# A change to a kernel

A Trainium2 kernel in raw Bass. Each change is traced through the code before it is run; then its result is given, and at the end why.

## The inputs

From the reference program:

~~~python
D_MODEL = 1024
BATCH = 1
SEQ = 256
DEPTH = 1
HEAD_DIM = 64
N_HEADS_MIX = D_MODEL // HEAD_DIM
N_FOX = N_HEADS_MIX // 2
N_MOBA = N_HEADS_MIX - N_FOX
FOX_W = N_FOX * HEAD_DIM
MOBA_W = N_MOBA * HEAD_DIM
IN_COLS = 3 * FOX_W + N_FOX + 3 * MOBA_W
FOX_Q_BLOCK = 128
MOBA_BLOCK = 256
MOBA_TOPK = 3
MOBA_Q_CHUNK = 16
N_BUCKETS = 32
MAX_DISTANCE = 128
N_MEM = 256
N_CROSS_HEADS = 4
CROSS_HEAD_DIM = D_MODEL // N_CROSS_HEADS
N_EXPERTS = 32
TOP_K = 4
D_EXPERT = D_MODEL
SWIGLU_LIMIT = 7.0
SWIGLU_ALPHA = 1.702
EXPERT_BLOCK = 128
DEEPNORM_ALPHA = (2 * DEPTH) ** 0.25
DEEPNORM_BETA = (8 * DEPTH) ** -0.25
LN_EPS = 1e-5
kernel_name = "fox_moba_hymba_deepnorm_moe"
_drawn_inputs = setup_inputs
def setup_inputs(seed: int = 0) -> dict:
    key = jax.random.key(seed)
    ks = jax.random.split(key, 24)
    D, L, F, E = D_MODEL, DEPTH, D_EXPERT, N_EXPERTS
    beta = DEEPNORM_BETA
    def nrm(k, shape, scale):
        return jax.random.normal(k, shape, jnp.float32) * scale
    col_scale = jnp.concatenate([
        jnp.ones((2 * FOX_W,), jnp.float32), jnp.full((FOX_W,), beta, jnp.float32),
        jnp.ones((N_FOX + 2 * MOBA_W,), jnp.float32), jnp.full((MOBA_W,), beta, jnp.float32)])
    return {
        "x": nrm(ks[0], (BATCH, SEQ, D), 1.0),
        "mem": nrm(ks[1], (BATCH, N_MEM, D), 1.0),
        "w_in": nrm(ks[2], (L, D, IN_COLS), D ** -0.5) * col_scale,
        "b_forget": 3.0 + nrm(ks[3], (L, N_FOX), 1.0),
        "w_mix_out": nrm(ks[4], (L, D, D), beta * D ** -0.5),
        "rel_bias": nrm(ks[5], (N_BUCKETS, N_MOBA), 0.5),
        "ln1_g": 1.0 + nrm(ks[6], (L, D), 0.02),
        "ln1_b": nrm(ks[7], (L, D), 0.02),
        "w_cq": nrm(ks[8], (L, D, D), D ** -0.5),
        "w_ck": nrm(ks[9], (L, D, D), D ** -0.5),
        "w_cv": nrm(ks[10], (L, D, D), beta * D ** -0.5),
        "w_co": nrm(ks[11], (L, D, D), beta * D ** -0.5),
        "ln2_g": 1.0 + nrm(ks[12], (L, D), 0.02),
        "ln2_b": nrm(ks[13], (L, D), 0.02),
        "w_router": nrm(ks[14], (L, D, E), D ** -0.5),
        "b_router": nrm(ks[15], (L, E), 0.01),
        "w_gate_up": nrm(ks[16], (L, E, D, 2 * F), beta * D ** -0.5),
        "b_gate_up": nrm(ks[17], (L, E, 2 * F), 0.01),
        "w_down": nrm(ks[18], (L, E, F, D), beta * F ** -0.5),
        "b_down": nrm(ks[19], (L, E, D), 0.01),
        "ln3_g": 1.0 + nrm(ks[20], (L, D), 0.02),
        "ln3_b": nrm(ks[21], (L, D), 0.02),
    }
def setup_inputs(seed=0):
    import zlib
    import numpy as np
    out = dict(_drawn_inputs(seed))
    spreads = {}
    factors = {'rel_bias': 2.713,
     'b_router': 20.811,
     'b_gate_up': 26.391,
     'b_down': 8.0,
     'ln3_g': 8.725,
     'ln3_b': 8.12}
    for name, (base, spread) in spreads.items():
        noise = np.random.default_rng([zlib.crc32(name.encode()), seed]).standard_normal(out[name].shape)
        drawn = base * np.exp(spread * noise) if base else spread * noise
        out[name] = __import__('jax').numpy.asarray(drawn.astype(out[name].dtype))
    for name, factor in factors.items():
        out[name] = (out[name] * factor).astype(out[name].dtype)
    return out
~~~

## The kernel

This version passes the check below. Parts that the changes do not touch are left out, as marked.

~~~python
import math
from contextlib import ExitStack
import numpy as np
import concourse.bass as bass
from concourse import mybir
P = 128
D = 1024
T = 256
TT = T // P
KD = D // P
HD = 64
NFOX = 8
# ... lines 13 to 15 left out
NMEM = 256
NCH = 4
CHD = D // NCH
NE = 32
F = D
TOPK = 4
# ... lines 22 to 26 left out
HALF = 512
CAP = 64
# ... lines 29 to 31 left out
MAXX = (T * TOPK) // CAP
NSTEP = NE + MAXX + 2
C_ID = 0
# ... lines 35 to 41 left out
C_IO64 = C_T5 + 3 * P
C_IO32 = C_IO64 + CAP
C_EID = C_IO32 + NE
C_BLK = C_EID + 1
# ... lines 46 to 53 stand in the diff
def t5_bucket(n):
    exact = NBUCKETS // 2
# ... lines 56 to 59 left out
def constants():
# ... lines 61 to 77 left out
    c[:, C_IO64:C_IO64 + CAP] = np.arange(1, CAP + 1)
    c[:, C_IO32:C_IO32 + NE] = np.arange(NE)
    c[:, C_EID] = i % NE
    c[:, C_BLK] = CAP * (i // NE + 1)
    c[:, C_EPS] = EPS
    c[:, C_STK:C_STK + NE] = (i[:, None] % NE) == np.arange(NE)[None, :]
# ... lines 84 to 94 stand in the diff
    order += [("kf", 0), ("kf", 1)] + [("mT", j) for j in range(4)]
    order += [("vf", 0), ("vf", 1), ("cT", 0)]
# ... lines 97 to 119 left out
def hybrid_layer(nc, x, mem, w_in, b_forget, w_mix_out, rel_bias, ln1_g, ln1_b, w_cq, w_ck, w_cv, w_co,
# ... lines 121 to 125 left out
    AX = mybir.AxisListType.X
    JOB = prefix_jobs()
    NJOB = len(JOB)
    ctx = ExitStack()
    with ctx:
        ctx.enter_context(nc.allow_non_contiguous_dma("rows of weights, skewed and broadcast rows"))
        def sb(name, shape, dt=f32):
            return ctx.enter_context(nc.sbuf_tensor(name, shape, dt))
        def sem(name):
            return ctx.enter_context(nc.semaphore(name))
        ring = sb("ring", [P, CH, 2048])
        K = sb("K", [P, NCONST])
        x_nat = sb("x_nat", [P, TT, D])
        reg_a = sb("reg_a", [P, 2048])
        reg_b = sb("reg_b", [P, KD, T])
        reg_c = sb("reg_c", [P, KD, T])
        reg_q = sb("reg_q", [P, 4096])
        reg_k = sb("reg_k", [P, 2048])
        reg_v = sb("reg_v", [P, TT, D])
        kcT = sb("kcT", [P, KD, NMEM])
        vc = sb("vc", [P, 2, D])
        L = sb("L", [P, 4, 512])
        PT = sb("PT", [P, 2, 512])
        NCt = sb("NCt", [P, 2, 3 * P])
# ... lines 150 to 159 left out
        mv = sb("mv", [P, 3, TT, 2])
        rstd = sb("rstd", [P, 3, TT, 2])
        wr = sb("wr", [P, KD, NE])
        brow = sb("brow", [P, NE])
        lg = sb("lg", [P, TT, NE])
        top = sb("top", [P, TT, 8])
        topi = sb("topi", [P, TT, 8], u32)
# ... lines 167 to 172 stand in the diff
        GT = sb("GT", [P, TT, NSTEP])
        SEL = sb("SEL", [P, NSTEP])
# ... lines 175 to 177 left out
        lng = reg_q[:, 2048:3072]
        lnb = reg_q[:, 3072:4096]
        t5row = L[0:NMOBA, 0, 0:3 * P]
        after = L[:, :, :].rearrange("p a b -> p (a b)")
        rep = after[:, 0:384].rearrange("p (j t q) -> p j t q", j=2, t=TT)
        repT = after[0:NQ, 384:896].rearrange("p (j t) -> p j t", j=2)
        S = after[:, 896:1152].rearrange("p (t c) -> p t c", t=TT)
        Sg = after[:, 1152:1408].rearrange("p (t c) -> p t c", t=TT)
        SgT = after[:, 1408:1664]
        bsel = after[:, 1664:1792].rearrange("p (i c) -> p i c", i=2)
        fz = PT[0:NFOX, :, :].rearrange("p a b -> p (a b)").rearrange("p (i t) -> p i t", i=4)
        t5t = reg_a[:, :].rearrange("p (h s) -> p h s", h=NMOBA)
        t5rev = t5t[:, :, ::-1]
        mem_nat = reg_a[:, :].rearrange("p (t d) -> p t d", t=2)
        x2 = mem_nat
# ... lines 193 to 200 stand in the diff
        oT = reg_b
        ysb = vc[:, 1, :]
        Xg = reg_k[:, 0:1024]
        gbuf = reg_k[:, 1024:1536]
        ubuf = reg_k[:, 1536:2048]
# ... lines 206 to 208 left out
        x1 = reg_v
        ident = K[:, C_ID:C_ID + P]
        bank = [ctx.enter_context(nc.psum_tensor(f"bank{b}", [P, HALF], f32)) for b in range(8)]
        gate_ps, up_ps, xy_ps, tr_ps = bank[0], bank[1], bank[2], bank[3]
        acc = [[bank[4], bank[5]], [bank[6], bank[7]]]
# ... lines 214 to 224 left out
        ln_in = [sem(f"ln{i}_in") for i in range(3)]
# ... lines 226 to 230 left out
        group_in = [sem(f"group_in{s}") for s in range(GSLOTS)]
        zeroed = sem("zeroed")
# ... lines 233 to 243 left out
        var_ready = sem("var_ready")
        std_ready = sem("std_ready")
        xhat_ready = sem("xhat_ready")
        gained = sem("gained")
        ln_out = sem("ln_out")
        ntop_ready = sem("ntop_ready")
        gexp_ready = sem("gexp_ready")
        mask_ready = sem("mask_ready")
# ... lines 252 to 257 left out
        chunk_in = [sem(f"chunk_in{c}") for c in range(CH)]
        chunks_used = sem("chunks_used")
        s_ready = sem("s_ready")
# ... lines 261 to 267 left out
        g_ready, sig_ready, gs_ready, h_ready = sem("g_ready"), sem("sig_ready"), sem("gs_ready"), sem("h_ready")
        hT_done, hT_sb = sem("hT_done"), sem("hT_sb")
# ... lines 270 to 275 stand in the diff
            if n >= 8:
                eng.wait_ge(evacuated[n % 8], n // 8)
        def wait_filled(eng, name):
            n = JOB[name]
            eng.wait_ge(filled[n % 8], n // 8 + 1)
        def wait_evacuated(eng, name):
            n = JOB[name]
            eng.wait_ge(evacuated[n % 8], n // 8 + 1)
        def B(name):
            return bank[JOB[name] % 8]
        def fill(ins, name):
            ins.then_inc(filled[JOB[name] % 8], 1)
        def evac(ins, name):
            ins.then_inc(evacuated[JOB[name] % 8], 1)
# ... lines 290 to 292 left out
        def wait_group(eng, g):
            n = GROUPS.index(g)
            eng.wait_ge(group_in[n % GSLOTS], 16 * (n // GSLOTS + 1))
# ... lines 296 to 298 left out
        def group_source(g):
# ... lines 300 to 302 left out
            else:
                w = {"ck": w_ck, "cv": w_cv, "wo": w_mix_out, "cq": w_cq, "co": w_co}[g[:2]][0]
                w = w[:, int(g[2]) * HALF:(int(g[2]) + 1) * HALF]
            return w.rearrange("(k p) n -> p k n", p=P)
        def chunk_source(e, c):
            if c < GUC:
                w = w_gate_up[0][bass.ds(e, 1), c * P:(c + 1) * P, :]
                return w.rearrange("o p n -> (o p) n")
            w = w_down[0][bass.ds(e, 1), (c - GUC) * 2 * P:(c - GUC + 1) * 2 * P, :]
# ... lines 312 to 317 stand in the diff
            def load_small(g):
                if g == "qf":
                    sp.dma_start(K[:, 0:P], consts[:, 0:P]).then_inc(ident_in, 16)
                    for tt in range(TT):
                        sp.dma_start(x_nat[:, tt, :], x[0, tt * P:(tt + 1) * P, :]).then_inc(x_in, 16)
                    sp.dma_start(wf[:, :, :], w_in[0][:, 3 * FW:3 * FW + NFOX].rearrange("(k p) n -> p k n", p=P)).then_inc(wf_in, 16)
                    sp.dma_start(bf[:, :], b_forget[0].rearrange("(h o) -> h o", o=1)).then_inc(wf_in, 16)
                elif g == "kf":
                    sp.dma_start(K[:, P:NCONST], consts[:, P:NCONST]).then_inc(const_in, 16)
                    sp.wait_ge(rel_one, 1)
                    sp.dma_start(rel1[0:NBUCKETS, :], rel_bias).then_inc(rel_in, 16)
                elif g == "vf":
                    sp.dma_start(mem_nat, mem[0].rearrange("(t p) d -> p t d", p=P)).then_inc(mem_in, 16)
                elif g == "vm":
                    for i, v in enumerate((ln1_g, ln1_b, ln2_g, ln2_b)):
                        sp.dma_start(lncol[:, i, :], v[0].rearrange("(k p) -> p k", p=P)).then_inc(lncol_in, 16)
                    sp.dma_start(wr[:, :, :], w_router[0].rearrange("(k p) n -> p k n", p=P)).then_inc(router_in, 16)
                    sp.dma_start(brow[:, :], b_router.to_broadcast([P, NE])).then_inc(router_in, 16)
            for n, g in enumerate(GROUPS):
                load_small(g)
                if n >= GSLOTS:
                    wait_filled(sp, (GROUPS[n - GSLOTS], 1))
# ... lines 340 to 349 stand in the diff
                elif c == CH - 1:
                    sp.wait_ge(y_done, n)
# ... lines 352 to 358 stand in the diff
            sp.wait_ge(tables_ready, 1)
            pairs = sp.value_load(ctl[0:1, MAXX:MAXX + 1], min_val=0, max_val=MAXX // 2)
            with sp.If(pairs > 0):
                with sp.Fori(0, pairs * 2) as m:
                    e = sp.value_load(ctl[0:1, bass.ds(m, 1)], min_val=0, max_val=NE - 1)
                    for c in range(CH):
# ... lines 365 to 373 stand in the diff
            nc.gpsimd.memset(RK[:, :, :], 0.0)
            nc.gpsimd.memset(GT[:, :, :], 0.0)
            nc.gpsimd.memset(SEL[:, :], 0.0).then_inc(zeroed, 1)
            def normalise(h, wid):
                pool.wait_ge(rsum_ready, h + 1)
                for tt, (a, b) in enumerate(wid):
# ... lines 380 to 399 stand in the diff
            def chain(ins):
                steps[0] += 1
                ins.then_inc(act_step, 1)
                act.wait_ge(act_step, steps[0])
            def load_ln(i, g, b):
                act.dma_start(lng[:, :], g.to_broadcast([P, D])).then_inc(ln_in[i], 16)
                act.dma_start(lnb[:, :], b.to_broadcast([P, D])).then_inc(ln_in[i], 16)
# ... lines 407 to 418 left out
            nc.scalar.activation(fz[:, 3, :], fz[:, 2, :], ACT.Ln, bias=1.0).then_inc(fl_ready, 1)
# ... lines 420 to 428 left out
            act.dma_start(t5t, bass.AP(t5_dram.tensor, t5_dram.offset, [[1, P], [3 * P, NMOBA], [1, 2 * P]])).then_inc(t5_in, 16)
            copy(("vf", 0), reg_v[:, 0, 0:HALF])
            def evac_projection(g, j):
                if g == "qm":
                    copy_q((g, j), 4 + 2 * j, HD ** -0.5)
                elif (g, j) == ("vm", 0):
                    copy((g, j), reg_v[:, 0, HALF:D])
                elif g[:2] == "cv":
                    c = int(g[2]) * HALF
                    copy((g, j), vc[:, j, c:c + HALF])
                elif g[:2] == "cq" and j == 0:
                    i = 4 * int(g[2])
                    copy((g, j), qcT[:, i:i + 2, :], B((g, j))[:, :].rearrange("p (a t) -> p a t", a=2), CHD ** -0.5)
            def exps(h, wid, src=None):
                act.wait_ge(logits_max, h + 1)
                for tt, (a, b) in enumerate(wid):
                    s = L[:, h % 4, a:b] if src is None else src[:, a:b]
                    last = nc.scalar.activation(L[:, h % 4, a:b], s, ACT.Exp, bias=negmax[:, h, tt:tt + 1],
                                                accum_out=psums[:, h, tt:tt + 1])
# ... lines 448 to 454 stand in the diff
                    continue
                s = n[0]
# ... lines 457 to 471 left out
            def std(i, tt):
                act.wait_ge(var_ready, TT * i + tt + 1)
                nc.scalar.activation(rstd[:, i, tt, 0:1], mv[:, i, tt, 1:2], ACT.Sqrt,
                                     bias=K[:, C_EPS:C_EPS + 1]).then_inc(std_ready, 1)
            def xT_copy(tag, i, tt):
                name = (tag, tt, 0)
                wait_filled(act, name)
                for k in range(4):
                    last = nc.scalar.activation(reg_b[:, k, tt * P:(tt + 1) * P], B(name)[:, k * P:(k + 1) * P],
                                                ACT.Identity, scale=lncol[:, i, k:k + 1], bias=lncol[:, i + 1, k:k + 1])
                evac(last, name)
            act.wait_ge(lncol_in, 64)
# ... lines 484 to 490 stand in the diff
                if what == "p":
                    evac_projection(*n)
                    continue
                s = n[0]
                if s < NCH:
                    evac(exps(NH + s, [(0, 256), (256, 512)], B(("cqk", s))), ("cqk", s))
                if 0 <= s - 1 < NCH:
# ... lines 498 to 500 left out
                    copy(("cpt", h), PT[:, h % 2, :])
                if 0 <= s - 2 < NCH:
                    h = s - 2
                    copy(("co", h), ocT[:, 2 * h:2 * h + 2, :], B(("co", h))[:, :].rearrange("p (a t) -> p a t", a=2))
            act.wait_ge(ln_out, TT)
            load_ln(1, ln2_g, ln2_b)
            nc.scalar.activation(rstd[:, 1, 0, 1:2], K[:, C_EPS:C_EPS + 1], ACT.Sqrt)
            act.wait_ge(moe_zeroed, 1)
            act.dma_start(bgu[0:NE, :], b_gate_up[0]).then_inc(bgu_in, 16)
            act.dma_start(bdn[0:NE, :], b_down[0]).then_inc(bdn_in, 16)
            for tt in range(TT):
                std(1, tt)
                xT_copy("x2T", 2, tt)
            nc.scalar.activation(rstd[:, 1, 0, 0:1], K[:, C_EPS:C_EPS + 1], ACT.Exp)
            act.wait_ge(ntop_ready, 1)
            for tt in range(TT):
                last = nc.scalar.activation(E[:, tt, :], lg[:, tt, :], ACT.Exp, bias=ntop[:, tt:tt + 1])
# ... lines 518 to 523 stand in the diff
                                     ACT.Copy).then_inc((xg0_sb, xg1_sb)[half], 1)
            def evac_xgT(half, m):
                act.wait_ge((xgTa_done, xgTb_done)[half], m)
                nc.scalar.activation(xgT[:, 4 * half:4 * half + 4, :],
# ... lines 528 to 533 left out
            def pair(p, first=False):
                for i in range(2):
                    act.wait_ge(g_ready, p * 2 + (i + 1))
                    nc.scalar.activation(sig, gbuf, ACT.Sigmoid, scale=SW_ALPHA).then_inc(sig_ready, 1)
                    if i == 0:
                        act.wait_ge(sgT_done, p + 1)
                        if not first:
                            act.wait_ge(scattered, p)
                        nc.scalar.activation(SgT[:, :], tr_ps[:, 0:T], ACT.Copy).then_inc(sgT_sb, 1)
# ... lines 543 to 546 left out
                    nc.scalar.activation(hT, tr_ps[:, :], ACT.Copy).then_inc(hT_sb, 1)
# ... lines 548 to 550 left out
            pair(0, first=True)
            with act.Fori(1, NE // 2) as p:
                pair(p)
            act.wait_ge(tables_ready, 1)
            extra = act.value_load(ctl[0:1, MAXX:MAXX + 1], min_val=0, max_val=MAXX // 2)
# ... lines 556 to 563 stand in the diff
            def chain(ins):
                steps[0] += 1
                ins.then_inc(dve_step, 1)
                dve.wait_ge(dve_step, steps[0])
            def copy(name, dst, src=None):
                wait_filled(dve, name)
                evac(nc.vector.tensor_copy(dst, B(name)[:, :] if src is None else src), name)
# ... lines 571 to 581 left out
            nc.vector.scalar_tensor_tensor(out=fz[:, 1, :], in0=fz[:, 0, :], scalar=-1.0, in1=fz[:, 0, :],
                                           op0=ALU.mult, op1=ALU.max).then_inc(fz_ready, 1)
# ... lines 584 to 587 left out
            dve.wait_ge(zeroed, 1)
# ... lines 589 to 598 left out
            def evac_projection(g, j):
                if g == "km":
                    copy((g, j), kT[:, 4 + 2 * j:6 + 2 * j, :], two((g, j)))
                elif (g, j) == ("vm", 1):
                    copy((g, j), reg_v[:, 1, HALF:D])
                elif g[:2] == "ck":
                    i = 4 * int(g[2]) + 2 * j
                    copy((g, j), kcT[:, i:i + 2, :], two((g, j)))
                elif g[:2] == "cq" and j == 1:
                    i = 4 * int(g[2]) + 2
                    wait_filled(dve, (g, j))
                    evac(nc.vector.tensor_scalar(qcT[:, i:i + 2, :], two((g, j)), CHD ** -0.5, None, ALU.mult), (g, j))
# ... lines 611 to 615 left out
            for what, *item in MIXER:
# ... lines 617 to 622 left out
                if h < NH:
# ... lines 624 to 643 left out
                    for tt, (a, b) in enumerate([(0, P), (P, 3 * P)]):
                        last = nc.vector.tensor_reduce(out=negmax[:, h, tt:tt + 1], in_=L[:, h % 4, a:b], op=ALU.max,
                                                       axis=AX, negate=True)
                    last.then_inc(logits_max, 1)
            def residual(i, src, dst, groups, tag):
                for tt in range(TT):
                    for half in range(2):
                        name = (groups[half], tt)
                        wait_filled(dve, name)
                        cols = slice(half * HALF, (half + 1) * HALF)
# ... lines 654 to 658 left out
                    nc.vector.bn_aggr(mv[:, i, tt, :], stats[:, i, tt, :, :].rearrange("p a b -> p (a b)")).then_inc(var_ready, 1)
                    dve.wait_ge(var_ready, TT * i + tt + 1)
                    dve.wait_ge(std_ready, TT * i + tt + 1)
                    chain(nc.vector.reciprocal(rstd[:, i, tt, 1:2], rstd[:, i, tt, 0:1]))
                    for half in range(2):
                        cols = slice(half * HALF, (half + 1) * HALF)
                        nc.vector.tensor_scalar(dst[:, tt, cols], dst[:, tt, cols], mv[:, i, tt, 0:1], rstd[:, i, tt, 1:2],
                                                ALU.subtract, ALU.mult).then_inc(xhat_ready, 1)
                dve.wait_ge(lncol_in, 64)
                for tt in range(TT):
                    name = (tag, tt, 1)
                    wait_filled(dve, name)
                    for k in range(4):
                        last = nc.vector.tensor_scalar(reg_b[:, 4 + k, tt * P:(tt + 1) * P], B(name)[:, k * P:(k + 1) * P],
# ... lines 673 to 681 stand in the diff
                if what == "p":
                    evac_projection(*item)
                    continue
                h = item[0]
                if 1 <= h <= NCH:
                    wait_evacuated(dve, ("cqk", h - 1))
                    nc.vector.reciprocal(rsums[:, NH + h - 1, :], psums[:, NH + h - 1, :]).then_inc(rsum_ready, 1)
                if h < NCH:
                    name = ("cqk", h)
                    wait_filled(dve, name)
                    nc.vector.tensor_reduce(out=negmax[:, NH + h, :], in_=two(name), op=ALU.max, axis=AX,
# ... lines 693 to 698 stand in the diff
            wait_filled(dve, name)
            evac(nc.vector.tensor_tensor(lg[:, :, :], B(name)[:, 0:TT * NE].rearrange("p (a e) -> p a e", a=TT),
                                         brow[:, :].rearrange("p (o e) -> p o e", o=1).to_broadcast([P, TT, NE]), ALU.add), name)
# ... lines 702 to 704 left out
            chain(last)
            nc.vector.tensor_scalar(ntop[:, :], top[:, :, 0], -1.0, None, ALU.mult).then_inc(ntop_ready, 1)
            for tt in range(TT):
                last = nc.vector.max_index(topi[:, tt, :], top[:, tt, :], lg[:, tt, :])
# ... lines 709 to 726 stand in the diff
                                                      op0=ALU.mult, op1=ALU.mult, accum_out=gsum[:, tt, 0:1])
# ... lines 728 to 740 stand in the diff
                dve.wait_ge(tab_sb, 1)
                chain(nc.vector.tensor_reduce(out=cand[:, 0:1], in_=repT[:, 0, :], op=ALU.max, axis=AX))
                chain(nc.vector.tensor_scalar(repT[:, 0, :], repT[:, 0, :], K[0:NQ, C_BLK:C_BLK + 1], None, ALU.subtract))
                nc.vector.tensor_scalar(cand[:, 1:2], cand[:, 0:1], K[0:NQ, C_BLK:C_BLK + 1], None, ALU.is_gt).then_inc(cand_ready, 1)
                dve.wait_ge(cand_ready, 1)
                dve.wait_ge(pos_done, 1)
                chain(nc.vector.tensor_copy(cand[:, 2:3], xy_ps[0:NQ, 0:1]))
                nc.vector.tensor_scalar(Pq[:, :], K[0:NQ, C_IO32:C_IO32 + MAXX], cand[:, 2:3], cand[:, 1:2],
                                        ALU.is_equal, ALU.mult).then_inc(pq_ready, 1)
                dve.wait_ge(over_done, 1)
                ov = xy_ps
                for tt in range(TT):
                    nc.vector.tensor_copy(RK[:, tt, NE:NE + MAXX], ov[:, tt * MAXX:(tt + 1) * MAXX])
                    nc.vector.tensor_copy(GT[:, tt, NE:NE + MAXX], ov[:, (2 + tt) * MAXX:(3 + tt) * MAXX])
                nc.vector.tensor_copy(SEL[:, NE:NE + MAXX], ov[:, 4 * MAXX:5 * MAXX])
                nc.vector.tensor_copy(ctl[:, 0:MAXX], ov[0:1, 5 * MAXX:6 * MAXX])
# ... lines 757 to 776 stand in the diff
            for b in range(XB):
                nc.vector.tensor_copy(rep[:, 0, :, b * NE:(b + 1) * NE], RK[:, :, 0:NE])
                last = nc.vector.tensor_copy(rep[:, 1, :, b * NE:(b + 1) * NE], GT[:, :, 0:NE])
            last.then_inc(rep_ready, 1)
            def pair(p, first=False):
                for i in range(2):
# ... lines 783 to 789 left out
                    nc.vector.tensor_tensor(gs, gbuf, sig, ALU.mult).then_inc(gs_ready, 1)
                    dve.wait_ge(gs_ready, n1)
                    dve.wait_ge(gu_read, n1)
                    nc.vector.scalar_tensor_tensor(out=hbuf, in0=ubuf, scalar=1.0, in1=gs,
                                                   op0=ALU.add, op1=ALU.mult).then_inc(h_ready, 1)
                    if first and i == 0:
                        further_blocks()
                    if i == 0:
                        places(S, p + 1, False).then_inc(s_ready, 1)
                    else:
                        places(Sg, p + 1, True).then_inc(sg_ready, 1)
                    dve.wait_ge(y_done, n1)
                    rows = slice(i * CAP, (i + 1) * CAP)
                    nc.vector.tensor_copy(ysb[rows, 0:HALF], xy_ps[0:CAP, :])
                    nc.vector.tensor_copy(ysb[rows, HALF:D], xy_ps[CAP:P, :]).then_inc(y_sb, 1)
            pair(0, first=True)
            with dve.Fori(1, NE // 2) as p:
                pair(p)
            extra = dve.value_load(ctl[0:1, MAXX:MAXX + 1], min_val=0, max_val=MAXX // 2)
# ... lines 809 to 830 stand in the diff
            def transposes(src, tag, j):
                name = (tag, j)
# ... lines 833 to 850 left out
            def columns_out(g, j, src, arrived=None):
                w = group_tile(g)
                wait_group(pe, g)
                name = (g, j)
                wait_bank(pe, name)
                for a in range(2):
                    c = (2 * j + a) * P
                    for k in range(KD):
                        if arrived and a == 0:
                            arrived(k)
                        last = mm(B(name)[:, a * T:(a + 1) * T], w[:, k, c:c + P], src[:, k, :],
                                  start=(k == 0), stop=(k == KD - 1))
                fill(last, name)
            def tokens_out(g, tt, src, arrived=None):
                w = group_tile(g)
                wait_group(pe, g)
                name = (g, tt)
                wait_bank(pe, name)
                for k in range(KD):
                    if arrived:
                        arrived(k)
                    last = mm(B(name)[:, :], src[:, k, tt * P:(tt + 1) * P], w[:, k, :],
                              start=(k == 0), stop=(k == KD - 1))
                fill(last, name)
# ... lines 875 to 899 left out
            for what, *item in MIXER:
# ... lines 901 to 941 left out
                if 0 <= s - 3 < NH:
# ... lines 943 to 952 left out
                    cols = slice(h * HD, (h + 1) * HD)
# ... lines 954 to 969 left out
            def normed_arrived(tag):
                def arrived(k):
                    if k % 4 == 0:
                        for tt in range(TT):
                            wait_evacuated(pe, (tag, tt, k // 4))
                return arrived
            transpose_normed("x1T", x1, 0)
# ... lines 977 to 983 stand in the diff
                    name = ("cqk", s)
# ... lines 985 to 987 left out
                    for tt in range(TT):
                        for kk in range(2):
                            last = mm(B(name)[:, tt * NMEM:(tt + 1) * NMEM], qcT[:, 2 * s + kk, tt * P:(tt + 1) * P],
# ... lines 991 to 1024 left out
            for tt in range(TT):
                for half in range(2):
                    wait_evacuated(pe, ("x2T", tt, half))
# ... lines 1028 to 1042 left out
            pe.wait_ge(mask_ready, 1)
# ... lines 1044 to 1051 left out
            def gather(m):
                pe.wait_ge(s_ready, m)
                for half in range(2):
                    dst = (xy_ps, tr_ps)[half]
# ... lines 1056 to 1065 left out
            pe.wait_ge(ln_out, 2 * TT)
# ... lines 1067 to 1069 left out
            def base():
# ... lines 1071 to 1080 left out
                mm(xy_ps[0:NQ, 0:1], K[0:NQ, C_STR:C_STR + NQ], cand[:, 1:2], start=True, stop=True).then_inc(pos_done, 1)
# ... lines 1082 to 1088 left out
                for j in range(2):
                    for tt in range(TT):
                        c = (2 * j + tt) * MAXX
                        mm(xy_ps[:, c:c + MAXX], repT[:, j, tt * P:(tt + 1) * P], Pq[:, :], start=True, stop=True)
                mm(xy_ps[:, 4 * MAXX:5 * MAXX], K[0:NQ, C_SEL:C_SEL + P], Pq[:, :], start=True, stop=True)
# ... lines 1094 to 1105 stand in the diff
                    pe.wait_ge(gu_read, n)
                pe.wait_ge(bsel_ready, n + 1)
                for ps, c0 in ((gate_ps, 0), (up_ps, F)):
                    for half in range(2):
                        c = c0 + half * HALF
                        mm(ps[half * CAP:(half + 1) * CAP, :], bsel[:, i, :], bgu[:, c:c + HALF], start=True, stop=False)
                if i == 0:
                    pe.wait_ge(xgTa_sb, p + 1)
                for k in range(KD):
# ... lines 1115 to 1125 stand in the diff
            def transpose_h(n1):
                pe.wait_ge(h_ready, n1)
# ... lines 1128 to 1130 left out
            def down(p, n, ks):
                for k in ks:
                    c, j = GUC + k // 2, k % 2
                    if j == 0:
                        pe.wait_ge(chunk_in[c], n * 16 + 16)
# ... lines 1136 to 1142 left out
                if k == KD - 1:
                    last.then_inc(y_done, 1)
            def pair(p, first=False):
                gate_up(p, 0, first)
                if first:
                    base()
# ... lines 1149 to 1155 stand in the diff
                    last = nc.tensor.transpose(tr_ps[:, tt * P:(tt + 1) * P], Sg[:, tt, :], ident)
                last.then_inc(sgT_done, 1)
# ... lines 1158 to 1160 left out
                if first:
# ... lines 1162 to 1175 left out
            with pe.Fori(1, NE // 2) as p:
                pair(p)
            pe.wait_ge(tables_ready, 1)
            extra = pe.value_load(ctl[0:1, MAXX:MAXX + 1], min_val=0, max_val=MAXX // 2)
            with pe.If(extra > 0):
                with pe.Fori(NE // 2, extra + NE // 2) as p:
# ... lines 1182 to 1188 stand in the diff
    import concourse.bacc as bacc
    from concourse.bass_utils import run_bass_kernel_spmd
# ... lines 1191 to 1198 left out
~~~

## The check

Each version is built for the chip and then run in the instruction-level simulator with its race detector on. The run must end, and the outputs must be finite and agree with the reference within bounds. A version can fail by a data race, a semaphore race, a deadlock, NaN or inf, wrong values, a read of memory that it has not written, or a refusal by the build. The simulator fills memory that was never written with NaN and refuses most reads of bytes that still belong to an earlier tile.

## Change 1, to the kernel above

~~~diff
--- before.py
+++ after.py
@@ -46,8 +46,8 @@
 C_EPS = C_BLK + 1
 C_STK = C_EPS + 1
 NCONST = C_STK + NE
-GROUPS = ["qf", "kf", "vf", "qm", "km", "vm", "ck0", "ck1", "cv0", "cv1",
-          "wo0", "wo1", "cq0", "cq1", "co0", "co1"]
+GROUPS = ["qf", "kf", "vf", "qm", "km", "vm", "ck0", "ck1", "cv0", "wo0",
+          "wo1", "cv1", "cq0", "cq1", "co0", "co1"]
 GSLOTS = 6
 CH = 12
 GUC = 8
@@ -84,11 +84,11 @@
     return c
 MIXER = [("p", "qm", 0), ("a", 0), ("p", "qm", 1), ("a", 1), ("p", "km", 0), ("a", 2), ("p", "km", 1), ("a", 3),
          ("p", "vm", 0), ("p", "vm", 1), ("a", 4), ("a", 5), ("p", "ck0", 0), ("a", 6), ("a", 7), ("p", "ck0", 1),
-         ("a", 8), ("a", 9), ("p", "ck1", 0), ("a", 10), ("a", 11), ("p", "ck1", 1), ("a", 12), ("p", "cv0", 0),
-         ("a", 13), ("a", 14), ("p", "cv0", 1), ("a", 15), ("a", 16), ("a", 17), ("p", "cv1", 0), ("a", 18),
-         ("p", "wo0", 0), ("p", "wo1", 0), ("p", "wo0", 1), ("p", "wo1", 1), ("p", "cv1", 1)]
+         ("a", 8), ("a", 9), ("p", "ck1", 0), ("a", 10), ("a", 11), ("a", 12), ("p", "ck1", 1), ("a", 13), ("a", 14),
+         ("p", "cv0", 0), ("a", 15), ("a", 16), ("p", "cv0", 1), ("a", 17), ("a", 18),
+         ("p", "wo0", 0), ("p", "wo1", 0), ("p", "wo0", 1), ("p", "wo1", 1), ("p", "cv1", 0)]
 CROSS = [("p", "cq0", 0), ("p", "cq0", 1), ("a", 0), ("p", "cq1", 0), ("a", 1), ("p", "cq1", 1), ("a", 2),
-         ("a", 3), ("a", 4), ("a", 5)]
+         ("a", 3), ("p", "cv1", 1), ("a", 4), ("a", 5)]
 def prefix_jobs():
     order = [("xT", j) for j in range(4)] + [("f", 0)]
     order += [("qf", 0), ("qf", 1), ("t5", 0)]
@@ -167,6 +167,7 @@
         topf = sb("topf", [P, TT, 8])
         ntop = sb("ntop", [P, TT])
         M = sb("M", [P, TT, NE])
+        eq4 = kcT[:, 6:8, :].rearrange("p a b -> p (a b)")[:, 0:TT * TOPK * NE].rearrange("p (t j e) -> p t j e", t=TT, j=TOPK)
         E = sb("E", [P, TT, NE])
         gsum = sb("gsum", [P, TT, 2])
         RK = sb("RK", [P, TT, NSTEP])
@@ -193,8 +194,8 @@
         qpad = reg_q[:, :].rearrange("p (i e t) -> p i e t", i=NH // 2, e=2)
         kT = reg_k[:, :].rearrange("p (i t) -> p i t", i=NH // 2)
         qcT = reg_q[:, 0:2048].rearrange("p (i t) -> p i t", i=KD)
-        xgT = reg_q[:, 0:1024].rearrange("p (k c) -> p k c", k=KD)
-        hT = reg_q[:, 1024:1536]
+        xgT = PT[:, :, :].rearrange("p a b -> p (a b)").rearrange("p (k c) -> p k c", k=KD)
+        hT = NCt[:, :, :].rearrange("p a b -> p (a b)")[:, 0:512]
         bgu = kcT[:, :, :].rearrange("p k m -> p (k m)")
         bdn = vc[:, 0, :]
         memT = ocT = reg_c
@@ -270,6 +271,11 @@
         y_done, y_sb = sem("y_done"), sem("y_sb")
         sgT_done, sgT_sb = sem("sgT_done"), sem("sgT_sb")
         scattered = sem("scattered")
+        tile_done = sem("tile_done")
+        scale_ready = sem("scale_ready")
+        normed = sem("normed")
+        gained3 = sem("gained3")
+        biased_pool, biased_dve = sem("biased_pool"), sem("biased_dve")
         stored = sem("stored")
         def wait_bank(eng, name):
             n = JOB[name]
@@ -312,6 +318,9 @@
             return w.rearrange("o (j p) n -> p (o j) n", p=P)
         def chunk_tile(c):
             return ring[:, c, :] if c < GUC else ring[:, c, :].rearrange("p (j n) -> p j n", j=2)
+        early = [x_nat[:, :, :].rearrange("p t d -> p (t d)"), reg_q[:, 0:2048], reg_c[:, :, :].rearrange("p k t -> p (k t)")]
+        def second_tile(c):
+            return early[c] if c < len(early) else chunk_tile(c)
         block = ctx.enter_context(nc.Block())
         @block.sync
         def _(sp):
@@ -340,10 +349,10 @@
                 sp.dma_start(group_tile(g), group_source(g)).then_inc(group_in[n % GSLOTS], 16)
             def load_chunk(e, c):
                 sp.dma_start(chunk_tile(c), chunk_source(e, c)).then_inc(chunk_in[c], 16)
-            for n in range(len(GROUPS) - GSLOTS, len(GROUPS)):
-                wait_filled(sp, (GROUPS[n], 1))
-                for c in (2 * (n % GSLOTS), 2 * (n % GSLOTS) + 1):
-                    load_chunk(0, c)
+            def load_early(c, left):
+                wait_evacuated(sp, left) if c == 0 else wait_filled(sp, left)
+                sp.wait_ge(chunk_in[c], 16)
+                sp.dma_start(early[c], chunk_source(1, c)).then_inc(chunk_in[c], 16)
             def wait_used(c, n):
                 if c == GUC - 1:
                     sp.wait_ge(gu_done, n)
@@ -352,7 +361,18 @@
                 else:
                     counted = c + 1 if c < GUC else c
                     sp.wait_ge(chunks_used, n * (CH - 2) + (counted - (CH - 2)))
-            with sp.Fori(1, NE) as n:
+            for n in sorted(range(len(GROUPS) - GSLOTS, len(GROUPS)), key=lambda n: JOB[GROUPS[n], 1]):
+                if GROUPS[n] == "co0":
+                    load_early(0, ("wo1", 1))
+                    load_early(1, ("cqk", NCH - 1))
+                wait_filled(sp, (GROUPS[n], 1))
+                for c in (2 * (n % GSLOTS), 2 * (n % GSLOTS) + 1):
+                    load_chunk(0, c)
+            load_early(2, ("co1", 1))
+            for c in range(len(early), CH):
+                wait_used(c, 1)
+                load_chunk(1, c)
+            with sp.Fori(2, NE) as n:
                 for c in range(CH):
                     wait_used(c, n)
                     load_chunk(n, c)
@@ -365,9 +385,11 @@
                         wait_used(c, m + NE)
                         load_chunk(e, c)
             for tt in range(TT):
-                sp.wait_ge(ln_out, 2 * TT + tt + 1)
-                sp.dma_start(out[0, tt * P:(tt + 1) * P, :], x_nat[:, tt, :]).then_inc(stored, 16)
-            sp.wait_ge(stored, 16 * TT)
+                for half in range(2):
+                    cols = slice(half * HALF, (half + 1) * HALF)
+                    sp.wait_ge((biased_pool, biased_dve)[half], tt + 1)
+                    sp.dma_start(out[0, tt * P:(tt + 1) * P, cols], x_nat[:, tt, cols]).then_inc(stored, 16)
+            sp.wait_ge(stored, 16 * TT * 2)
         @block.gpsimd
         def _(pool):
             nc.gpsimd.memset(c8[:, :], 0.0)
@@ -380,20 +402,27 @@
                     last = nc.gpsimd.tensor_scalar(L[:, h % 4, a:b], L[:, h % 4, a:b],
                                                    rsums[:, h, tt:tt + 1], None, ALU.mult)
                 last.then_inc(probs_ready, 1)
-            def ln_bias(i, dst):
+            def gain_and_bias(i, dst, tag):
                 pool.wait_ge(ln_in[i], 32)
                 for tt in range(TT):
+                    wait_filled(pool, (tag, tt, 1))
+                    nc.gpsimd.tensor_tensor(dst[:, tt, :], dst[:, tt, :], lng, ALU.mult).then_inc(gained, 1)
                     pool.wait_ge(gained, TT * i + tt + 1)
-                    nc.gpsimd.tensor_tensor(dst[:, tt, :], dst[:, tt, :], lnb[:, :], ALU.add).then_inc(ln_out, 1)
+                    nc.gpsimd.tensor_tensor(dst[:, tt, :], dst[:, tt, :], lnb, ALU.add).then_inc(ln_out, 1)
             for h in range(NH):
                 normalise(h, [(0, P), (P, 3 * P)])
-            ln_bias(0, x1)
+            gain_and_bias(0, x1, "x1T")
             for h in range(NH, NH + NCH):
                 normalise(h, [(0, 256), (256, 512)])
             wait_filled(pool, ("co", NCH - 1))
             nc.gpsimd.memset(bgu, 0.0)
             nc.gpsimd.memset(bdn, 0.0).then_inc(moe_zeroed, 1)
-            ln_bias(1, x2)
+            gain_and_bias(1, x2, "x2T")
+            pool.wait_ge(ln_in[2], 32)
+            for tt in range(TT):
+                pool.wait_ge(gained3, 2 * tt + 1)
+                nc.gpsimd.tensor_tensor(x_nat[:, tt, 0:HALF], x_nat[:, tt, 0:HALF], lnb[:, 0:HALF],
+                                        ALU.add).then_inc(biased_pool, 1)
         @block.scalar
         def _(act):
             steps = [0]
@@ -448,7 +477,7 @@
                 return last
             for what, *n in MIXER:
                 if what == "p":
-                    if n[0] == "cv1" and n[1] == 1:
+                    if n[0] == "cv1":
                         nc.scalar.activation(rstd[:, 0, 0, 1:2], K[:, C_EPS:C_EPS + 1], ACT.Sqrt)
                         continue
                     evac_projection(*n)
@@ -484,7 +513,7 @@
             act.wait_ge(const_in, 16)
             std(0, 0)
             std(0, 1)
-            evac_projection("cv1", 1)
+            evac_projection("cv1", 0)
             xT_copy("x1T", 0, 0)
             xT_copy("x1T", 0, 1)
             for what, *n in CROSS:
@@ -518,6 +547,7 @@
             last.then_inc(gexp_ready, 1)
             act.wait_ge(ln_out, 2 * TT)
             load_ln(2, ln3_g, ln3_b)
+            nc.scalar.activation(ntop[:, 0:1], K[:, C_EPS:C_EPS + 1], ACT.Sigmoid)
             def evac_xg(half, m):
                 act.wait_ge((xg0_done, xg1_done)[half], m)
                 nc.scalar.activation(Xg[:, half * HALF:(half + 1) * HALF], (xy_ps, tr_ps)[half][:, :],
@@ -556,8 +586,14 @@
             with act.If(extra > 0):
                 with act.Fori(NE // 2, extra + NE // 2) as p:
                     pair(p)
+            nc.scalar.activation(rstd[:, 2, 0, 0:1], K[:, C_EPS:C_EPS + 1], ACT.Sqrt)
             for tt in range(TT):
                 std(2, tt)
+            for tt in range(TT):
+                act.wait_ge(scale_ready, tt + 1)
+                for half in range(2):
+                    nc.scalar.activation(x_nat[:, tt, half * HALF:(half + 1) * HALF], acc[tt][half][:, :], ACT.Identity,
+                                         scale=rstd[:, 2, tt, 1:2], bias=mv[:, 2, tt, 1:2]).then_inc(normed, 1)
         @block.vector
         def _(dve):
             steps = [0]
@@ -673,9 +709,6 @@
                                                        lncol[:, 2 * i, 4 + k:5 + k], lncol[:, 2 * i + 1, 4 + k:5 + k],
                                                        ALU.mult, ALU.add)
                     evac(last, name)
-                dve.wait_ge(ln_in[i], 32)
-                for tt in range(TT):
-                    nc.vector.tensor_tensor(dst[:, tt, :], dst[:, tt, :], lng[:, :], ALU.mult).then_inc(gained, 1)
             wait_filled(dve, ("o", NH // 2 - 1))
             residual(0, x_nat, x1, ("wo0", "wo1"), "x1T")
             for what, *item in CROSS:
@@ -693,6 +726,8 @@
                                             negate=True).then_inc(logits_max, 1)
             dve.wait_ge(ln_out, TT)
             residual(1, x1, x2, ("co0", "co1"), "x2T")
+            dve.wait_ge(zeroed, 1)
+            nc.vector.tensor_copy(SEL[:, 0:NE], K[:, C_ID:C_ID + NE])
             copy(("rpart", 0), NCt[:, 0, 0:T], B(("rpart", 0))[:, 0:T])
             dve.wait_ge(router_in, 32)
             name = ("router", 0)
@@ -709,18 +744,29 @@
             chain(last)
             chain(nc.vector.tensor_copy(topf[:, :, :], topi[:, :, :]))
             io32 = K[:, C_IO32:C_IO32 + NE]
-            for j in range(TOPK):
-                for tt in range(TT):
-                    if j == 0:
-                        last = nc.vector.tensor_scalar(M[:, tt, :], io32, topf[:, tt, 0:1], None, ALU.is_equal)
-                    else:
-                        last = nc.vector.scalar_tensor_tensor(out=M[:, tt, :], in0=io32, scalar=topf[:, tt, j:j + 1],
-                                                              in1=M[:, tt, :], op0=ALU.is_equal, op1=ALU.add)
-                if j == TOPK - 1:
-                    last.then_inc(mask_ready, 1)
-                    dve.wait_ge(mask_ready, 1)
-                else:
-                    chain(last)
+            chain(nc.vector.tensor_tensor(eq4[:, :, :, :], io32.rearrange("p (t j e) -> p t j e", t=1, j=1).to_broadcast([P, TT, TOPK, NE]),
+                                          topf[:, :, 0:TOPK].rearrange("p t (j e) -> p t j e", e=1).to_broadcast([P, TT, TOPK, NE]),
+                                          ALU.is_equal))
+            nc.vector.tensor_reduce(out=M[:, :, :], in_=eq4[:, :, :, :].rearrange("p t j e -> p t e j"), op=ALU.add,
+                                    axis=AX).then_inc(mask_ready, 1)
+            dve.wait_ge(mask_ready, 1)
+            name = ("rank", 0)
+            wait_filled(dve, name)
+            evac(nc.vector.tensor_tensor(RK[:, :, 0:NE], B(name)[:, 0:TT * NE].rearrange("p (a e) -> p a e", a=TT),
+                                         M[:, :, :], ALU.mult), name)
+            wait_evacuated(dve, name)
+            io64 = K[:, C_IO64:C_IO64 + CAP]
+            def places(dst, p, gates):
+                for i in range(2):
+                    for tt in range(TT):
+                        rk = RK[:, tt, bass.ds(p * 2 + i, 1)]
+                        if gates:
+                            last = nc.vector.tensor_scalar(dst[:, tt, i * CAP:(i + 1) * CAP], io64, rk,
+                                                           GT[:, tt, bass.ds(p * 2 + i, 1)], ALU.is_equal, ALU.mult)
+                        else:
+                            last = nc.vector.tensor_scalar(dst[:, tt, i * CAP:(i + 1) * CAP], io64, rk, None, ALU.is_equal)
+                return last
+            places(S, 0, False).then_inc(s_ready, 1)
             dve.wait_ge(gexp_ready, 1)
             for tt in range(TT):
                 last = nc.vector.scalar_tensor_tensor(out=E[:, tt, :], in0=E[:, tt, :], scalar=1.0, in1=M[:, tt, :],
@@ -728,13 +774,8 @@
             chain(last)
             chain(nc.vector.reciprocal(gsum[:, :, 1], gsum[:, :, 0]))
             for tt in range(TT):
-                nc.vector.tensor_scalar(GT[:, tt, 0:NE], E[:, tt, :], gsum[:, tt, 1:2], None, ALU.mult)
-            name = ("rank", 0)
-            wait_filled(dve, name)
-            chain(nc.vector.tensor_copy(SEL[:, 0:NE], K[:, C_ID:C_ID + NE]))
-            evac(nc.vector.tensor_tensor(RK[:, :, 0:NE], B(name)[:, 0:TT * NE].rearrange("p (a e) -> p a e", a=TT),
-                                         M[:, :, :], ALU.mult), name)
-            wait_evacuated(dve, name)
+                last = nc.vector.tensor_scalar(GT[:, tt, 0:NE], E[:, tt, :], gsum[:, tt, 1:2], None, ALU.mult)
+            chain(last)
             def further_blocks():
                 dve.wait_ge(tab_done, 1)
                 nc.vector.tensor_copy(repT[:, :, :], xy_ps[0:NQ, :].rearrange("p (j t) -> p j t", j=2)).then_inc(tab_sb, 1)
@@ -757,20 +798,8 @@
                 nc.vector.tensor_scalar(ctl[:, MAXX:MAXX + 1], ov[0:1, 6 * MAXX:6 * MAXX + 1], 0.5, 0.25,
                                         ALU.mult, ALU.add).then_inc(tables_ready, 1)
                 dve.wait_ge(tables_ready, 1)
-            io64 = K[:, C_IO64:C_IO64 + CAP]
-            def places(dst, p, gates):
-                for i in range(2):
-                    for tt in range(TT):
-                        rk = RK[:, tt, bass.ds(p * 2 + i, 1)]
-                        if gates:
-                            last = nc.vector.tensor_scalar(dst[:, tt, i * CAP:(i + 1) * CAP], io64, rk,
-                                                           GT[:, tt, bass.ds(p * 2 + i, 1)], ALU.is_equal, ALU.mult)
-                        else:
-                            last = nc.vector.tensor_scalar(dst[:, tt, i * CAP:(i + 1) * CAP], io64, rk, None, ALU.is_equal)
-                return last
             def select(i, step):
                 nc.vector.tensor_copy(bsel[:, i, :], SEL[:, bass.ds(step, 1)].to_broadcast([P, CAP])).then_inc(bsel_ready, 1)
-            places(S, 0, False).then_inc(s_ready, 1)
             for i in range(2):
                 select(i, i)
             places(Sg, 0, True).then_inc(sg_ready, 1)
@@ -809,22 +838,26 @@
             with dve.If(extra > 0):
                 with dve.Fori(NE // 2, extra + NE // 2) as p:
                     pair(p)
-            dve.wait_ge(scattered, extra + NE // 2)
-            for tt in range(TT):
+            for tt in range(TT):
+                dve.wait_ge(tile_done, tt + 1)
                 for half in range(2):
                     last = nc.vector.bn_stats(stats[:, 2, tt, half, :], acc[tt][half][:, :])
                 chain(last)
                 nc.vector.bn_aggr(mv[:, 2, tt, :], stats[:, 2, tt, :, :].rearrange("p a b -> p (a b)")).then_inc(var_ready, 1)
-            dve.wait_ge(ln_in[2], 32)
-            for tt in range(TT):
+                dve.wait_ge(var_ready, TT * 2 + tt + 1)
                 dve.wait_ge(std_ready, TT * 2 + tt + 1)
                 chain(nc.vector.reciprocal(rstd[:, 2, tt, 1:2], rstd[:, 2, tt, 0:1]))
+                nc.vector.tensor_scalar(mv[:, 2, tt, 1:2], mv[:, 2, tt, 0:1], rstd[:, 2, tt, 1:2], -1.0,
+                                        ALU.mult, ALU.mult).then_inc(scale_ready, 1)
+            dve.wait_ge(ln_in[2], 32)
+            for tt in range(TT):
                 for half in range(2):
-                    last = nc.vector.tensor_scalar(x_nat[:, tt, half * HALF:(half + 1) * HALF], acc[tt][half][:, :],
-                                                   mv[:, 2, tt, 0:1], rstd[:, 2, tt, 1:2], ALU.subtract, ALU.mult)
-                chain(last)
-                chain(nc.vector.tensor_tensor(x_nat[:, tt, :], x_nat[:, tt, :], lng[:, :], ALU.mult))
-                nc.vector.tensor_tensor(x_nat[:, tt, :], x_nat[:, tt, :], lnb[:, :], ALU.add).then_inc(ln_out, 1)
+                    cols = slice(half * HALF, (half + 1) * HALF)
+                    dve.wait_ge(normed, 2 * tt + half + 1)
+                    nc.vector.tensor_tensor(x_nat[:, tt, cols], x_nat[:, tt, cols], lng[:, cols], ALU.mult).then_inc(gained3, 1)
+                dve.wait_ge(gained3, 2 * tt + 2)
+                nc.vector.tensor_tensor(x_nat[:, tt, HALF:D], x_nat[:, tt, HALF:D], lnb[:, HALF:D],
+                                        ALU.add).then_inc(biased_dve, 1)
         @block.tensor
         def _(pe):
             mm = nc.tensor.matmul
@@ -977,7 +1010,10 @@
             for what, *item in CROSS:
                 if what == "p":
                     g, j = item
-                    columns_out(g, j, reg_b, normed_arrived("x1T") if (g, j) == ("cq0", 0) else None)
+                    if g == "cv1":
+                        tokens_out(g, j, memT)
+                    else:
+                        columns_out(g, j, reg_b, normed_arrived("x1T") if (g, j) == ("cq0", 0) else None)
                     continue
                 s = item[0]
                 if s < NCH:
@@ -1094,12 +1130,11 @@
                 mm(xy_ps[0:1, 5 * MAXX:6 * MAXX], K[0:NQ, C_EID:C_EID + 1], Pq[:, :], start=True, stop=True)
                 mm(xy_ps[0:1, 6 * MAXX:6 * MAXX + 1], K[0:NQ, C_ONE:C_ONE + 1], cand[:, 1:2],
                    start=True, stop=True).then_inc(over_done, 1)
-            def scatter():
-                for tt in range(TT):
-                    for half in range(2):
-                        last = mm(acc[tt][half][:, :], SgT[:, tt * P:(tt + 1) * P], ysb[:, half * HALF:(half + 1) * HALF],
-                                  start=False, stop=False, skip_group_check=True)
-                last.then_inc(scattered, 1)
+            def scatter(tt):
+                for half in range(2):
+                    last = mm(acc[tt][half][:, :], SgT[:, tt * P:(tt + 1) * P], ysb[:, half * HALF:(half + 1) * HALF],
+                              start=False, stop=False, skip_group_check=True)
+                return last
             def gate_up(p, i, first):
                 n = p * 2 + i
                 if not (first and i == 0):
@@ -1115,11 +1150,12 @@
                     if i == 0 and k == KD // 2:
                         pe.wait_ge(xgTb_sb, p + 1)
                     pe.wait_ge(chunk_in[k], n * 16 + 16)
+                    w = second_tile(k) if first and i == 1 else chunk_tile(k)
                     for ps, c0 in ((gate_ps, 0), (up_ps, F)):
                         for half in range(2):
                             c = c0 + half * HALF
                             last = mm(ps[half * CAP:(half + 1) * CAP, :], xgT[:, k, i * CAP:(i + 1) * CAP],
-                                      ring[:, k, c:c + HALF], start=False, stop=(k == KD - 1))
+                                      w[:, c:c + HALF], start=False, stop=(k == KD - 1))
                     if k < KD - 1:
                         last.then_inc(chunks_used, 1)
                 last.then_inc(gu_done, 1)
@@ -1149,7 +1185,8 @@
                 else:
                     pe.wait_ge(y_sb, p * 2)
                     pe.wait_ge(sgT_sb, p)
-                    scatter()
+                    scatter(0)
+                    scatter(1).then_inc(scattered, 1)
                 pe.wait_ge(sg_ready, p + 1)
                 pe.wait_ge(xgTb_sb, p + 1)
                 for tt in range(TT):
@@ -1182,7 +1219,8 @@
                     pair(p)
             pe.wait_ge(y_sb, extra * 2 + NE)
             pe.wait_ge(sgT_sb, extra + NE // 2)
-            scatter()
+            for tt in range(TT):
+                scatter(tt).then_inc(tile_done, 1)
 INS = ["x", "mem", "w_in", "b_forget", "w_mix_out", "rel_bias", "ln1_g", "ln1_b", "w_cq", "w_ck", "w_cv", "w_co",
        "ln2_g", "ln2_b", "w_router", "b_router", "w_gate_up", "b_gate_up", "w_down", "b_down", "ln3_g", "ln3_b"]
 def kernel(**inputs):
~~~

### Trace

1. The diff in order.
 - `GROUPS`: cv1 moves from index 9 to 11; wo0 and wo1 move to 9 and 10. Touches ring slots and `group_in`.
 - `MIXER`/`CROSS`: `("p","cv1",0)` becomes last in MIXER. `("p","cv1",1)` moves into CROSS after `("a",3)`. Touches job numbers and banks.
 - New `eq4`: a view of `kcT[:, 6:8, :]`.
 - `xgT` moves to PT and `hT` to NCt.
 - New semaphores `tile_done`, `scale_ready`, `normed`, `gained3`, `biased_*`.
 - `early`: x_nat, `reg_q[:, 0:2048]` and reg_c hold chunks 0 to 2 of expert 1. SP's loads are reordered and its loop starts at 2.
 - SP stores the output by halves.
 - Pool takes the gain of LN 0 and 1 and half of the last bias.
 - Act: cv1 handling, table preloads, and a final normalise out of `acc`.
 - DVE: gains removed, SEL moved, mask by `eq4`, rank and `places` moved up, new LN3 tail.
 - PE: cv1 inside CROSS, `scatter(tt)`, `second_tile`.

2. Group slots. With `GSLOTS = 6`: ck0:0, ck1:1, cv0:2, wo0:3, wo1:4, cv1:5, cq0:0, cq1:1, co0:2, co1:3. The load of cv1 (n=11) waits for `("vm",1)`, co0 (n=14) for `("cv0",1)`, and co1 (n=15) for `("wo0",1)`. All three fills stand in MIXER, ahead of the groups' uses. The SP group loop therefore ends without waiting on a CROSS job, and no cycle appears.

3. Early chunks. The last six groups sorted by their second job are wo1, cq0, cq1, cv1, co0, co1. Before co0, chunks 8, 9, 0, 1, 2, 3, 10 and 11 are requested, so `sp.wait_ge(chunk_in[c], 16)` for c = 0 and 1 can be met, and for c = 2 also. Each semaphore then has one DMA in flight, as the Trainium skill's DMA page asks. x_nat is taken after `("wo1",1)` is evacuated, reg_q's lower half after `("cqk",3)` is filled, and reg_c after `("co1",1)` is filled. `lng` and `lnb` lie at 2048:4096 of reg_q, outside chunk 1. In the loop, n=2 waits for use count 2 and the target is ring again. PE reads `second_tile(k)` only for n=1. This place closes.

4. cv1 inside CROSS. PE now runs `tokens_out(g, j, memT)` for `("cv1",1)` after `("a",3)`. Does memT still hold the transposed memory then? The context line is `memT = ocT = reg_c`. Act in CROSS runs `copy(("co", h), ocT[:, 2 * h:2 * h + 2, :], ...)` with `h = s - 2`. At s=2 it writes reg_c[:, 0:2, :], and at s=3 reg_c[:, 2:4, :]. `tokens_out` with tt=1 reads `src[:, k, 128:256]` for k = 0 to 7, so k = 0 to 3 fall in those writes. The old order had `("p","cv1",1)` at the end of MIXER, before any `co`.

5. Is there an order between these accesses? PE's lines for `cpt` and `co` are left out. Act handles co(s-2) at step s and the last step is `("a",5)`, so act's s=3 copy needs co(1) filled, and act proceeds in that order. If PE fills co(1) after cv1 instead, it does so in `("a",4)` or later; but the matching act step is `("a",3)`, and CROSS ends at s=5 with co(3), which is lag 2. With lag 2, PE fills co(0) in `("a",2)` and co(1) in `("a",3)`, then issues cv1.
 Act's `copy` waits only for `filled` of that `co`, which precedes cv1 on PE. Nothing printed makes act wait for cv1's matmuls before writing reg_c[:, 2:4, :]. In the other direction, cv1 waits by `wait_bank` for the job eight places earlier. With three jobs per full step (cqk, cpt, co) that job is about cpt(0), evacuated before co(0)'s copy. The probabilities for head 2 depend on act's `exps` of s=2, which precede the co(0) copy in act's order. So act's reg_c writes and PE's reg_c reads are unordered. If act wins, co(0) and co(1) values enter V for memory rows 128 to 255, columns 512:1024. If PE wins, the value is right but still unguarded. This is a data race on SBUF, and no placement of the two makes both co(0)/co(1) copies wait for cv1.

6. `eq4`. Its bytes are kcT columns 1536 to 1791 in every partition: 2·4·32 = 256 values. `bgu = kcT[...]` flattened is 2048 columns wide. Pool zeroes it, then act issues `act.dma_start(bgu[0:NE, :], b_gate_up[0])` with `bgu_in`, before `std(1, tt)`. DVE writes `eq4` later, after the router logits, over rows 0 to 31 and columns 1536:1792, where the DMA puts the up biases. PE then reads `bgu[:, c:c + HALF]` with c = F + 512 = 1536. Does DVE wait for `bgu_in`? No printed DVE line between residual(1) and the `eq4` write waits on it. That is a DMA write and a DVE write to the same bytes with no order seen. On the likely timing, where the DMA lands first, the up biases (drawn with factor 26.391) are replaced by 0 or 1, so the values are also wrong. This is a second fault, met later than step 5.

7. xgT and hT. PT holds the cross-attention transposes until co(3). `xgT` is first written after the gather, far behind `("co",3)`. `hT` takes NCt columns 0:512, while `("rpart",0)` uses 0:256; its readers lie in the router phase before the first expert's h. The sizes are 1024 and 512 of 768, so both fit.

8. Gains on Pool. `wait_filled(pool, (tag, tt, 1))` comes after PE's second half transpose of dst, and PE completes matmuls in program order, so the in-place multiply follows PE's reads. The bias waits for `gained`, on the same partitions. All operands are SBUF, which is legal for Pool.

9. LN3 tail. `tile_done` is raised per tile by `scatter(tt)`. DVE then reads that tile's banks 4 and 5 while PE may write 6 and 7, which are different banks. Act reads `acc` after `scale_ready`, whose chain follows bn_stats. `mv[...,1:2]` is overwritten after `std_ready`, so Sqrt has read it. Act on tile 0 uses banks 4 and 5 while DVE's stats use 6 and 7. x_nat's early chunk was consumed long before. Pool adds the first half after `gained3 >= 2*tt+1` and DVE the second after 2·tt+2. The stores wait on the matching semaphore, and the total 16·2·2 = 64 fits.

10. Moved rank and places. RK is evacuated and awaited before `places(S, 0, False)`. `dve.wait_ge(zeroed, 1)` precedes the SEL copy. GT is chained before `places(Sg, ...)`. These close.

11. Weighing. The first fault met is step 5: the cv1 matmuls read reg_c while act's copies of `co` write the same bytes with no wait between them. The `eq4` overlay on `bgu` is a second unordered pair and would give wrong biases even with no detector. With the race detector on, the forecast is a data race during cross attention; wrong values is the alternative if either pair happens to be ordered by an unseen line.

Verdict before the run: it fails with a data race (chance of passing: 3 in 100).

### Result

The version failed with a data race.

~~~text
RaceCondition: Single-core race (core 0)
READ(reg_c) without proper synchronization with prior op WRITE(reg_c) which is Activation instruction #102, but this READ is only synchronized with Activation instructions through #101.
Prior Instruction I-659 : ACT Activation wait:S[filled7]>=12 out=[dt.float32@reg_c_set:[[2048, 128], [1, 512]]] in=[dt.float32@bank7_set:[[512, 128], [1, 512]], 0, 1, 0] func=ActivationFunctionType.Copy  update:S[evacuated7]++1
Current Instruction I-2262 :  PE Matmult wait:S[evacuated3]>=12 out=[dt.float32@bank3_set:[[512, 128], [1, 512]]] in=[dt.float32@ring_set+20480:[[24576, 128], [1, 512]], dt.float32@reg_c_set+128:[[2048, 128], [1, 128]]] start_tensor_calc=True stop_tensor_calc=False tile_size=(128, 128) tile_position=(0, 0) 
~~~

## Trying a fix

Step 5 found it: I-659 is the copy of ("co", 0) into `ocT`, I-2262 the first `memT` read of ("cv1", 1). That projection must precede co(0) on PE, before ("a", 2). Step 6's overlay of `eq4` on live `bgu` needs dead columns, those of `S`.

~~~diff
--- before.py
+++ after.py
@@ -88,6 +88,6 @@
          ("p", "cv0", 0), ("a", 15), ("a", 16), ("p", "cv0", 1), ("a", 17), ("a", 18),
          ("p", "wo0", 0), ("p", "wo1", 0), ("p", "wo0", 1), ("p", "wo1", 1), ("p", "cv1", 0)]
-CROSS = [("p", "cq0", 0), ("p", "cq0", 1), ("a", 0), ("p", "cq1", 0), ("a", 1), ("p", "cq1", 1), ("a", 2),
-         ("a", 3), ("p", "cv1", 1), ("a", 4), ("a", 5)]
+CROSS = [("p", "cq0", 0), ("p", "cq0", 1), ("a", 0), ("p", "cq1", 0), ("a", 1), ("p", "cq1", 1), ("p", "cv1", 1),
+         ("a", 2), ("a", 3), ("a", 4), ("a", 5)]
 def prefix_jobs():
     order = [("xT", j) for j in range(4)] + [("f", 0)]
@@ -168,5 +168,4 @@
         ntop = sb("ntop", [P, TT])
         M = sb("M", [P, TT, NE])
-        eq4 = kcT[:, 6:8, :].rearrange("p a b -> p (a b)")[:, 0:TT * TOPK * NE].rearrange("p (t j e) -> p t j e", t=TT, j=TOPK)
         E = sb("E", [P, TT, NE])
         gsum = sb("gsum", [P, TT, 2])
@@ -184,4 +183,5 @@
         repT = after[0:NQ, 384:896].rearrange("p (j t) -> p j t", j=2)
         S = after[:, 896:1152].rearrange("p (t c) -> p t c", t=TT)
+        eq4 = after[:, 896:1152].rearrange("p (t j e) -> p t j e", t=TT, j=TOPK)
         Sg = after[:, 1152:1408].rearrange("p (t c) -> p t c", t=TT)
         SgT = after[:, 1408:1664]
~~~

The fill of co(0) now follows the cv1 matmuls on PE, so the copy is ordered after their reads; co(2) also finds V evacuated before cpt(2). Bank numbers after co(1) stay. `eq4` needs exactly the 256 columns of `S`, and DVE waits for `mask_ready` before refilling them. The remaining risk is a left-out view inside `early`, or the last Sqrt preload sharing its output with `std(2, 0)`. A pass is more likely than not. Chance of passing: 72 in 100.

The patched version failed with a data race.

~~~text
RaceCondition: Single-core race (core 0)
WRITE(ntop) without proper synchronization with prior op READ(ntop) which is Activation instruction #127, but this WRITE is only synchronized with Activation instructions through #125.
Prior Instruction I-700 : ACT Activation wait:S[ntop_ready]>=1 out=[dt.float32@E_set:[[64, 128], [1, 32]]] in=[dt.float32@lg_set:[[64, 128], [1, 32]], dt.float32@ntop_set:[[2, 128], [1, 1]], 1, 0] func=ActivationFunctionType.Exp 
Current Instruction I-705 : ACT Activation out=[dt.float32@ntop_set:[[2, 128], [1, 1]]] in=[dt.float32@K_set+1634:[[1667, 128], [1, 1]], 0, 1, 0] func=ActivationFunctionType.Sigmoid 
~~~

### A second try, on top of the first

The race on `reg_c` is gone; a fault of change 1 that it hid now shows. I-700 is an Exp of act that reads `ntop` as its bias; I-705 is the added Sigmoid preload, which writes `ntop[:, 0:1]`. The read is Activation instruction #127, and at the write act is only synchronized through #125: queue order on act does not count for the detector, and the waits between, on `ln_out` and inside no `chain`, do not cover #127. The preload needs a cell with no access still open. `rstd[:, 2, 1, 1:2]` is untouched until DVE's last reciprocal, which waits for `std_ready`. The Sqrt preload before `std(2, tt)` makes the same slip: it writes `rstd[:, 2, 0, 0:1]`, which `std(2, 0)` writes again with no wait on act between. `rstd[:, 2, 0, 1:2]` cures it.

~~~diff
--- before.py
+++ after.py
@@ -548,5 +548,5 @@
             act.wait_ge(ln_out, 2 * TT)
             load_ln(2, ln3_g, ln3_b)
-            nc.scalar.activation(ntop[:, 0:1], K[:, C_EPS:C_EPS + 1], ACT.Sigmoid)
+            nc.scalar.activation(rstd[:, 2, 1, 1:2], K[:, C_EPS:C_EPS + 1], ACT.Sigmoid)
             def evac_xg(half, m):
                 act.wait_ge((xg0_done, xg1_done)[half], m)
@@ -587,5 +587,5 @@
                 with act.Fori(NE // 2, extra + NE // 2) as p:
                     pair(p)
-            nc.scalar.activation(rstd[:, 2, 0, 0:1], K[:, C_EPS:C_EPS + 1], ACT.Sqrt)
+            nc.scalar.activation(rstd[:, 2, 0, 1:2], K[:, C_EPS:C_EPS + 1], ACT.Sqrt)
             for tt in range(TT):
                 std(2, tt)
~~~

Both preloads now write cells of their own, and DVE overwrites each only after a `std_ready` count that act raises later in its order. The preload before `std(1, tt)` uses the same form and passed in the kernel above. No count or space changes. What remains untested is the expert loop: left-out views such as those for the sigmoid could overlap `early`, and the tail of the third norm has not run yet. A pass is likelier than a further race. Chance of passing: 70 in 100.

The patched version passed the check.

The pass, without a chip run, bears out the whole patch, a cure; the `eq4` and Sqrt hunks were not tested alone. It gives up cv1's matmuls between `("a", 3)` and `("a", 4)`. The claim "must precede co(0)" is too strong, since an `ocT` laid over a dead buffer other than `memT`'s would also do. "no wait on act between" is false: `std` waits for `var_ready`, which does not cover the preload. "The same slip" is too close: that pair is a write after a write, and no message reported it.

## Why change 1 failed

Where two names share bytes, the last read of those bytes under the old name must be finished before the first write to them under the new one. This follows from `memT = ocT = reg_c` and the waits in the code. Before the change `("p", "cv1", 1)` ended MIXER, so each `co` fill that act's copy awaited came after it on PE. A wait by PE for the copy would have silenced the message and still given wrong values, because the copy destroys transposed memory that cv1 needs.

The second fault has its own rule, from its message: the race detector does not take queue order on act as ordering a write after a read of the same cell. The message shows no harm on a chip from this pair. To pass the check, a scratch output of a table preload therefore needs a cell whose earlier accesses are all covered by waits or an explicit drain.

On a chip the first fault does harm too: the engines run independently, and whenever the copy lands first, the values for memory rows 128 to 255, columns 512:1024, are wrong.

The trace in hindsight. Steps 4 and 5 decided the first fault. The end of step 5 is false: with `("p", "cv1", 1)` before the first `co` on PE, as in the patched version, both copies wait for cv1 through `filled` of their `co`. One sentence of step 9 is also false, without harm: act runs `std(2, 1)`, which waits for the `var_ready` of tile 1, before it normalises tile 0, so DVE's statistics over banks 6 and 7 are finished by then.

Step 5, and the first try with it, rested on left-out PE and job-order lines. The first message supports it: `filled7>=12` gives job 95 for co(0), and `evacuated3>=12` gives job 99 for cv1, whose bank predecessor, job 91, would be cpt(0) as step 5 supposed.

Step 6's fault, `eq4` over the `bgu` columns that the DMA fills, was never run on its own, since the first try moved `eq4` together with cv1. The trace missed the race on `ntop`: step 1 lists the table preloads, but no later step checks where they write.

To carry over. When a job is moved later in a schedule, list every alias of its operands (here `memT = ocT = reg_c`) and check that no write under the other name now falls before the moved read. Check the scratch output of each added instruction in the same way, against its own engine's earlier accesses too.
